# A change to a kernel

A Trainium2 kernel in Tile. Each change is traced through the code before it is run; then its result is given, and at the end why.

## The inputs

From the reference program:

~~~python
D_MODEL = 1024
BATCH = 1
SEQ = 1024
DEPTH = 2
CHUNK = 64
Q_BLOCK = 128
FOX_HEADS = 8
FOX_HEAD_DIM = 64
FOX_WIDTH = FOX_HEADS * FOX_HEAD_DIM
POOL_WINDOWS = (2, 4, 8, 16)
POOL_GROUPS = len(POOL_WINDOWS)
POOL_WIDTH = D_MODEL - FOX_WIDTH
POOL_GROUP_DIM = POOL_WIDTH // POOL_GROUPS
EVEN_IN_WIDTH = 3 * FOX_WIDTH + FOX_HEADS + POOL_WIDTH
LRU_WIDTH = D_MODEL
LRU_HEADS = 4
LRU_HEAD_DIM = LRU_WIDTH // LRU_HEADS
CONV_WIDTH = 4
LRU_C = 8.0
D_FF = -(-8 * D_MODEL // (3 * 256)) * 256
RMS_EPS = 1e-6
DEPTH_2 = 1
MLSTM_HEADS = 4
MLSTM_WIDTH = D_MODEL
MLSTM_HEAD_DIM = MLSTM_WIDTH // MLSTM_HEADS
MLSTM_CHUNK = 128
S5_WIDTH = D_MODEL // 2
S5_GROUP = 16
S5_GROUPS = S5_WIDTH // S5_GROUP
S5_STATE = 64
DT_MIN = 0.001
DT_MAX = 0.1
N_BRANCHES = 2
NORM_EPS = 1e-6
IN_TOTAL = 3 * MLSTM_WIDTH + 2 * MLSTM_HEADS + 2 * S5_WIDTH + N_BRANCHES * D_MODEL
_first_inputs = second_inputs
_narrow_inputs = second_inputs
_drawn_inputs = setup_inputs
def setup_inputs(seed=0):
    out = dict(first_inputs(seed))
    for name, value in second_inputs(seed + 1).items():
        if name != "x":
            out[name + "_2"] = value
    return out
def setup_inputs(seed=0):
    import zlib
    import numpy as np
    out = dict(_drawn_inputs(seed))
    spreads = {}
    factors = {'od_b_a': 22.238, 'od_b_x': 8.0, 'b_i_2': 3.681, 'b_glu_2': 2.885}
    for name, (base, spread) in spreads.items():
        noise = np.random.default_rng([zlib.crc32(name.encode()), seed]).standard_normal(out[name].shape)
        drawn = base * np.exp(spread * noise) if base else spread * noise
        out[name] = __import__('jax').numpy.asarray(drawn.astype(out[name].dtype))
    for name, factor in factors.items():
        out[name] = (out[name] * factor).astype(out[name].dtype)
    return out
~~~

## The kernel

This version passes the check below. Parts that the changes do not touch are left out, as marked.

~~~python
from contextlib import ExitStack
import numpy as np
import concourse.bass as bass
import concourse.tile as tile
from concourse import mybir
from concourse._compat import with_exitstack
from concourse.masks import make_identity
F32 = mybir.dt.float32
F32R = mybir.dt.float32r
BF16 = mybir.dt.bfloat16
AF = mybir.ActivationFunctionType
ALU = mybir.AluOpType
AX = mybir.AxisListType
PSUM = bass.MemoryType.PSUM
D = 1024
NT = 8
T = 512
NH = 2
FFT = 22
EPS = 1e-6
NEG = -1e30
GATE, UP, DOWN = 0, 22, 0
I32 = mybir.dt.int32
PI = 3.141592653589793
MAGIC = 12582912.0
# ... lines 26 to 32 stand in the diff
        self.nslots, self.nraw, self.nwsp, self.nt2 = slots, nraw, nwsp, nt2
        self.cp = P("const")
        self.p = P("work")
        self.pp = P("psum", space=PSUM)
        self.dp = P("dram", space=bass.MemoryType.DRAM)
        c = self.cp
        self.ident = c.tile([128, 128], F32, name="ident")
        make_identity(nc, self.ident)
        self.ones2 = c.tile([128, 2], F32, name="ones2")
        nc.vector.memset(self.ones2, 1.0)
        self.pv = c.tile([128, io["pv"].shape[1]], F32, name="pvt")
        nc.sync.dma_start(self.pv, io["pv"])
# ... lines 45 to 66 stand in the diff
    def col(self, name, k, n=1):
        o = self.io["pvmap"][name] + k
        return self.pv[:, o:o + n]
    def _t(self, shape, dt, tag, bufs, name):
        return self.p.tile(list(shape), dt, tag=tag, bufs=bufs, name=name)
    def t4(self, name, shape=(128, 2, T), dt=F32R):
        return self._t(shape, dt, "t4", self.nslots, name)
    def t2(self, name, shape=(128, T), dt=F32, tag="t2", bufs=None):
        return self._t(shape, dt, tag, bufs or self.nt2, name)
    def small(self, name, shape, dt=F32, bufs=2):
        return self._t(shape, dt, name, bufs, name)
    def ps(self, name, shape=(128, T), dt=F32):
        return self.pp.tile(list(shape), dt, tag="ps", bufs=3, name=name)
    def pa(self, name, shape=(128, T), dt=F32):
        return self.pp.tile(list(shape), dt, tag="pa", bufs=3, name=name)
    def pn(self, name, shape=(128, T), dt=F32):
        return self.pp.tile(list(shape), dt, tag="pn", bufs=2, name=name)
# ... lines 84 to 95 stand in the diff
    def mm3(self, ps, sp, xs, ks=None, wk0=0):
        nc = self.nc
        n = len(xs)
        for k in range(n):
            h, l = sp[:, 0, wk0 + k], sp[:, 1, wk0 + k]
            nc.tensor.matmul(ps, h, xs[k][:, 0], start=k == 0, stop=False)
            nc.tensor.matmul(ps, h, xs[k][:, 1], start=False, stop=False)
            nc.tensor.matmul(ps, l, xs[k][:, 0], start=False, stop=k == n - 1)
    def split(self, src, name, scale=1.0, dst=None):
        nc = self.nc
        t = dst if dst is not None else self.t4(name)
        nc.scalar.activation(t[:, 0], src, AF.Copy, scale=scale)
        if scale == 1.0:
            nc.vector.tensor_tensor(t[:, 1], src, f(t[:, 0]), ALU.subtract)
        else:
            nc.vector.scalar_tensor_tensor(t[:, 1], src, scale, f(t[:, 0]), ALU.mult, ALU.subtract)
        return t
    def sumsq(self, xs):
        acc = None
        for x in xs:
            for i in range(2):
                acc = self.sumsq_step(acc, x[:, i])
        return acc
    def sumsq_step(self, acc, src):
        nc = self.nc
        q = self.t2("sq", tag="sq", bufs=2)
        nc.scalar.activation(q, src, AF.Square)
        if acc is not None:
            nc.vector.tensor_tensor(q, q, acc, ALU.add)
        return q
    def colsum(self, ss):
        pst = self.pn("sst")
# ... lines 128 to 138 stand in the diff
        nc.vector.reciprocal(r, s)
        t = self.small("nt", [128, 4])
        nc.vector.tensor_tensor(t, v, r, ALU.mult)
        nc.vector.tensor_tensor(t, t, r, ALU.mult)
        nc.vector.tensor_scalar(t, t, -0.5, 1.5, ALU.mult, ALU.add)
        nc.vector.tensor_tensor(r, r, t, ALU.mult)
        return r
    def bcast(self, r):
        pb = self.pn("rb")
        for b in range(4):
            self.nc.tensor.transpose(pb[:, 128 * b:128 * b + 128], r[:, b:b + 1].to_broadcast([128, 128]), self.ident)
        return pb
    def norm_steps(self, x, r, gname, gi, out):
        nc = self.nc
        pb = self.bcast(r)
        for k in range(NT):
            hf = self.t2("hf", tag="hf", bufs=2)
            nc.vector.scalar_tensor_tensor(hf, x[k // 2][:, k % 2], self.col(gname, gi * NT + k), pb, ALU.mult, ALU.mult)
            xs = self.t4("xs")
            nc.scalar.activation(xs[:, 0], hf, AF.Copy)
            nc.gpsimd.tensor_tensor(xs[:, 1], hf, f(xs[:, 0]), ALU.subtract)
            out.append(xs)
            yield
    def norm_apply(self, x, r, gname, gi):
        out = []
        self.drain(self.norm_steps(x, r, gname, gi, out))
        return out
    def finish_steps(self, h, m, ss, gname, gi, stats=True):
# ... lines 167 to 169 left out
        rs = self.rstd(ss, 1.0 / D)
        yield
        pb = self.bcast(rs)
        x, s2 = self.x[h], None
        for k in range(NT):
# ... lines 175 to 178 left out
            if stats:
                s2 = self.sumsq_step(s2, xa)
# ... lines 181 to 186 left out
    def finished(self):
        self.drain(self.fin)
    def x_spill(self, h):
        self.store_x(self.xres[h], self.x[h])
        self.x[h] = None
    def x_back(self, h):
        self.x[h] = self.load_x(self.xres[h])
    def proj_out(self, w, xs):
        nc = self.nc
        m, ss = [], None
        for c in range(4):
            mt = self.t4("m", dt=F32)
            for i, sp in enumerate(self.wpair(w, c)):
                ps = self.ps("po")
                self.mm3(ps, sp, xs)
                nc.scalar.activation(mt[:, i], ps, AF.Copy)
                ss = self.sumsq_step(ss, mt[:, i])
            m.append(mt)
        return m, ss
    def ffn(self, xs, l, hook=None, groups=(6, 6, 4, 6)):
        nc, io = self.nc, self.io
        m = [self.t4("macc", dt=F32) for _ in range(4)]
        ss = None
        g0 = 0
        for gi, gn in enumerate(groups):
            hid = []
            for j in range(g0, g0 + gn, 2):
                for i in range(2):
                    pg = self.ps("pg")
                    self.mm3(pg, self.wtile(io["wg"][l, j + i]), xs)
                    th = self.t2("th")
# ... lines 218 to 224 left out
            nb = self.start(hook()) if hook and gi == len(groups) - 1 else None
            for c in range(4):
                for i, sp in enumerate(self.wpair(io["wd"][l], c, slice(g0, g0 + gn))):
                    pd = self.ps("pd")
                    self.mm3(pd, sp, hid)
                    dst = m[c][:, i]
# ... lines 231 to 234 left out
                    if gi == len(groups) - 1:
                        ss = self.sumsq_step(ss, dst)
                    self.tick()
            if nb:
                self.drain(nb)
# ... lines 240 to 248 left out
    def store_x(self, dst, x):
        for k in range(4):
            self.nc.sync.dma_start(dst[256 * k:256 * k + 256].rearrange("(i p) t -> p i t", p=128), x[k])
# ... lines 252 to 255 left out
        nc.scalar.activation(e, e, AF.Exp, scale=-1.0)
# ... lines 257 to 272 left out
        sp = self.log1p_exp(lam, [128, NT])
# ... lines 274 to 286 left out
    def conv4(self, ps, wname, bname, k, halo, first, last, name):
        nc = self.nc
        w = lambda i: self.col(wname, i * NT + k)
        y = self.t2(name)
        nc.scalar.activation(y, ps, AF.Identity, scale=w(3), bias=self.col(bname, k))
        for i in range(3):
            s = 3 - i
            nc.vector.scalar_tensor_tensor(y[:, s:], ps[:, :T - s], w(i), y[:, s:], ALU.mult, ALU.add)
            if not first:
                nc.vector.scalar_tensor_tensor(y[:, :s], halo[:, i:], w(i), y[:, :s], ALU.mult, ALU.add)
        if not last:
            nc.vector.tensor_copy(halo, ps[:, T - 3:])
        return y
    def gelu2(self, ps, name, shape=(128, T)):
# ... lines 301 to 305 left out
        nc.scalar.activation(t, t, AF.Tanh, scale=0.7978845608028654)
# ... lines 307 to 310 left out
        for i, sp in enumerate(self.wpair(self.io["od_in"], 4 + hd)):
# ... lines 312 to 320 left out
        for sp in self.wpair(self.io["od_in"], hd):
# ... lines 322 to 348 left out
        nc.scalar.activation(e, e, AF.Sqrt, scale=0.25)
# ... lines 350 to 386 left out
    def xs_store(self, xs, h):
        for k in range(NT):
            self.nc.sync.dma_start(self.xsd[h][:, k], f(xs[k]))
    def xs_load(self, h):
        out = []
        for k in range(NT):
            t = self.t4("xs")
            self.nc.sync.dma_start(f(t), self.xsd[h][:, k])
            out.append(t)
        return out
    def wcols(self, src, name, nk=8, n=8):
        nc = self.nc
        raw = self.small(name + "r", [128, nk, n])
        nc.sync.dma_start(raw, src)
        sp = self.small(name, [128, 2, nk, n], F32R)
# ... lines 402 to 411 left out
        sp = self.wcols(w, "w8")
        pf = self.pn("pf")
# ... lines 414 to 416 left out
        pt = self.pn("pft")
# ... lines 418 to 425 left out
        lf = self.log_sigmoid(x, [128, 32])
        pc = self.pn("pc")
        for b in range(4):
            nc.tensor.transpose(pc[:8, 128 * b:128 * b + 128], lf[:, 8 * b:8 * b + 8], self.ident)
        cs = self.t2("cs")
# ... lines 431 to 438 left out
        nc, io = self.nc, self.io
        c0 = h * T
        ps = self.ps("pk")
# ... lines 442 to 454 left out
        ps = self.ps("pq")
# ... lines 456 to 466 left out
        ps = self.ps("pv")
        self.mm3(ps, self.wtile(io["ev_in"][8 + g]), xs)
        vf = self.t2("vf")
        nc.scalar.activation(vf, ps, AF.Copy)
        pt = self.pa("pvt")
# ... lines 472 to 474 left out
        pt = pt.rearrange("p (a d) -> p a d", d=64)
# ... lines 476 to 479 left out
    def attn(self, Q, KV, h, out):
        nc = self.nc
        for e in range(2):
# ... lines 483 to 497 left out
            pt = self.pn("pmt")
            nc.tensor.transpose(pt[:4, :128], mx[:, 0], self.ident)
            nm = self.small("nm", [4, 128], F32R)
# ... lines 501 to 503 left out
        of = self.t2("of")
        pd = self.pn("pden")
        for e in range(2):
            po = self.pn("pout")
            acc = None
            for j in range(n):
                kt, v = KV[j // 4]
                kt, jj = kt[e], j % 4
                t0 = max(0, j - 4 * h) * 128
# ... lines 513 to 521 left out
                P = self.t4("P")[:, :, :w]
# ... lines 523 to 526 left out
                lo = lambda **k: nc.tensor.matmul(po[:64, t0:], vj[:, 0], P[:, 1], **k)
# ... lines 528 to 533 left out
                if acc is None:
                    acc = p
# ... lines 536 to 538 left out
            ac = self.split(acc, "acc")
# ... lines 540 to 552 left out
    def pool(self, xs, h, out):
        nc, io = self.nc, self.io
        pw = self.wtile(io["ev_pw"])
        for c in range(2):
            for i, sp in enumerate(self.wpair(io["ev_in"], 6 + c)):
# ... lines 558 to 570 left out
                s, lo = u, 0
                k = 1
                while k < w:
                    s2 = self.t4("us", [128, T + 16], F32)
# ... lines 575 to 587 left out
                pf = self.t2("pf")
                nc.scalar.activation(pf, pp, AF.Copy, scale=self.col("ev_pool_scale", g))
                out.append(self.split(pf, "pout"))
    def even(self, xs, h):
# ... lines 592 to 594 left out
        for g in range(4):
            for _ in self.attn_proj(xs, g, h):
                self.tick(self.TA)
            self.drain()
            K, Q, v = self.kqv
            KV = []
            if h < NH - 1:
                for i, t in enumerate((K[0], K[1], v)):
                    nc.sync.dma_start(self.kvd[h][g][i], f(t).rearrange("p a b -> p (a b)") if i < 2 else f(t).rearrange("p a l d -> p (a l d)"))
            for hh in range(h):
                t = [self.t4("kl"), self.t4("kl"), self.t4("vl", [128, 8, 2, 64])]
                for i in range(3):
                    nc.sync.dma_start(f(t[i]).rearrange("p a b -> p (a b)") if i < 2 else f(t[i]).rearrange("p a l d -> p (a l d)"), self.kvd[hh][g][i])
                KV.append((t[:2], t[2]))
            KV.append((K, v))
# ... lines 610 to 612 left out
        self.drain()
        return out + pool
    TA = 8
    def setup_b2(self):
        nc, c = self.nc, self.cp
        self.hskip = c.tile([128, NT], F32, name="hskip")
        self.hhg = c.tile([128, NT], F32, name="hhg")
        self.hbglu = c.tile([128, 4], F32, name="hbglu")
        for t, n, w in ((self.hskip, "skip_a_2", 8), (self.hhg, "head_g_2", 8), (self.hbglu, "b_glu_2", 4)):
# ... lines 622 to 634 stand in the diff
        self.s5k = [d([128, 2, 128], F32, name=f"s5k{g}") for g in range(16)]
# ... lines 636 to 642 stand in the diff
        nc = self.nc
        S = [128, 16]
        k, r, p = (self.small("sx" + s, S) for s in "krp")
        nc.vector.tensor_scalar(k, x, 1.4426950408889634, -150.0, ALU.mult, ALU.max)
        nc.vector.tensor_scalar(k, k, 130.0, MAGIC, ALU.min, ALU.add)
        nc.vector.tensor_scalar(k, k, MAGIC, None, ALU.subtract)
# ... lines 649 to 656 left out
        ki = self.small("sxi", S, I32)
# ... lines 658 to 669 left out
    def s5_tables(self):
        nc, io = self.nc, self.io
        S = [128, 16]
        V, G = nc.vector, nc.gpsimd
# ... lines 674 to 691 left out
        t0, t1 = sm("t0"), sm("t1")
# ... lines 693 to 702 left out
        cs, sn = sm("cs"), sm("sn")
        nc.scalar.activation(sn, ang, AF.Sin)
        V.scalar_tensor_tensor(t1, ang, -1.0, ang, ALU.mult, ALU.max)
        nc.scalar.activation(cs, t1, AF.Sin, scale=-1.0, bias=self.halfpi)
# ... lines 707 to 732 left out
        qr, qi, den, nr = sm("qr"), sm("qi"), sm("den"), sm("nr")
# ... lines 734 to 749 left out
        for g0 in range(0, 16, GT):
# ... lines 751 to 768 left out
            for gi in range(GT):
# ... lines 770 to 779 left out
                pt = self.pn("s5pt", [128, 2, 128])
# ... lines 781 to 790 left out
                kf = self.t2("s5kf", [128, 128])
# ... lines 792 to 800 left out
        for g0 in range(0, 16, 2):
# ... lines 802 to 805 left out
            for k in range(8):
# ... lines 807 to 810 left out
                G.tensor_tensor(tm[0], R[:, :, 0, s], er, ALU.mult)
                G.tensor_tensor(tm[1], R[:, :, 1, s], ei, ALU.mult)
                G.tensor_tensor(R[:, :, 0, d], tm[0], tm[1], ALU.subtract)
                G.tensor_tensor(tm[0], R[:, :, 0, s], ei, ALU.mult)
                G.tensor_tensor(tm[1], R[:, :, 1, s], er, ALU.mult)
                G.tensor_tensor(R[:, :, 1, d], tm[0], tm[1], ALU.add)
                if k % 2:
                    yield
            for i in range(2):
                nc.sync.dma_start(self.s5r[g0 + i], R[:, i])
            yield
    def s5_in(self, xs, h):
        nc, io = self.nc, self.io
        for c in range(2):
            for i, sp in enumerate(self.wpair(io["w2_in"], 12 + c)):
                ps = self.ps("pub")
                self.mm3(ps, sp, xs)
                v = ps.rearrange("p (b j) -> p j b", j=4)
                u = self.t4("ub", [128, 2, 4, 128])
# ... lines 830 to 835 stand in the diff
        for gt in range(16):
            k, q = gt // 4, 32 * (gt % 4)
            UW = self.t4("s5UW", [128, 2, 512])
# ... lines 839 to 843 left out
            RM = self.t4("s5RM", [128, 2, 2, 256], F32)
            R, m3 = RM[:, 0], RM[:, 1]
            nc.sync.dma_start(R, self.s5r[gt])
            yield
            px = self.pn("s5px", [128, 2, 256])
# ... lines 849 to 852 left out
            co = R[:, 0:1].to_broadcast([128, 2, 256])
            si = R[:, 1:2].to_broadcast([128, 2, 256])
            mp = self.t4("s5mp", [128, 2, 2, 256], F32)
# ... lines 856 to 872 left out
            OK = self.t4("s5OK", [128, 2, 512])
# ... lines 874 to 877 left out
            yield
            py = self.pn("s5py", [128, 256])
            mm = nc.tensor.matmul
            mm(py, K[:, 0], U[:, 0], start=True, stop=False)
            mm(py, K[:, 0], U[:, 1], start=False, stop=False)
            mm(py, K[:, 1], U[:, 0], start=False, stop=False)
            for c in range(2):
                mm(py, O[:, c, 0], s[:, c, 0], start=False, stop=False)
                mm(py, O[:, c, 0], s[:, c, 1], start=False, stop=False)
                mm(py, O[:, c, 1], s[:, c, 0], start=False, stop=c == 1)
            y = self.gelu2(py, "s5y", [128, 256])
            for i in range(4):
                nc.sync.dma_start(self.yd[k][q:q + 32, i], y[32 * i:32 * i + 32])
            yield
    def mgates(self, xs, h):
# ... lines 893 to 1006 stand in the diff
            sb = slice(t0, t0 + 128)
            px = self.pa("mpx")[:, :w]
            for e in range(2):
                mm(px, ks[e][:, 0, sb], qs[e][:, 0, t0:], start=e == 0, stop=False)
# ... lines 1011 to 1105 stand in the diff
        yn, ys = [], []
        for k in range(4):
            t = self.t2("y5", [128, 4, 128])
            nc.sync.dma_start(t, self.yd[k][:, :, 128 * h:128 * h + 128])
            y = self.t2("y5n")
            G.tensor_scalar(y.rearrange("p (b i) -> p i b", i=4), t, 1.0, 0.0, ALU.mult, ALU.add)
            yn.append(y)
            ys.append(self.split(y, "y5s", 0.5))
        yb = []
        for c in range(2):
            wz = self.wpair(io["w2_in"], 14 + c)
            wg = self.wpair(io["w2_glu"], c)
            for i in range(2):
                k = 2 * c + i
                ps = self.ps("pzb")
                self.mm3(ps, wz[i], xs)
                z = self.t2("zb")
                nc.scalar.activation(z, ps, AF.Tanh, scale=0.5)
                V.scalar_tensor_tensor(z, z, 1.0, ps, ALU.add, ALU.mult)
                pg = self.ps("pgl")
                self.mm3(pg, wg[i], ys)
                t = self.t2("glu")
                nc.scalar.activation(t, pg, AF.Tanh, scale=0.5, bias=self.hbglu[:, k:k + 1])
# ... lines 1129 to 1134 stand in the diff
            pr = []
            for i in range(2):
                ps = self.ps("pg1")
                self.mm3(ps, w1[i], xs)
                t = self.t2("g1")
                nc.scalar.activation(t, ps, AF.Tanh, scale=0.5)
                pa = self.ps("pya")
# ... lines 1142 to 1147 stand in the diff
                self.mm3(ps, w2[i], xs)
                t = self.t2("g2")
                nc.scalar.activation(t, ps, AF.Tanh, scale=0.5)
                pb = self.ps("pyb")
                self.mm3(pb, wb[i], yb)
# ... lines 1153 to 1186 stand in the diff
        self.x, self.r = [None, None], [None, None]
        def load(h):
            self.x[h] = self.load_x(io["x"][:, h * T:h * T + T])
        def norm(h, gname, gi, out):
            return self.norm_steps(self.x[h], self.r[h], gname, gi, out)
        def first(h):
            load(h)
            t = self.x[h]
            return self.norm_apply(t, self.rstd(self.sumsq(t), 1.0 / D), "mix_pre_g", 0)
        xs[0] = first(0)
        for h in range(NH):
# ... lines 1198 to 1200 left out
            else:
                self.finished()
                xs[0] = self.norm_apply(self.x[0], self.r[0], "ffn_pre_g", 0)
            m, ss = self.proj_out(io["ev_out"], y)
            load(h)
            self.finish(h, m, ss, "mix_post_g", 0)
        def ffn(l, h, g, groups=(6, 6, 4, 6)):
# ... lines 1208 to 1211 left out
            m, ss = self.ffn(xs[h], l, hook, groups)
# ... lines 1213 to 1216 left out
        bg = self.start(self.s5_tables())
# ... lines 1218 to 1221 left out
        self.drain(bg)
        y, st = [[], []], {}
        for h in range(NH):
            for hd in range(4):
                if hd or not h:
                    self.odd_conv(xs[h], h, hd, st)
                    self.odd_gate(xs[h], hd, st)
                if h == 0 and hd == 1:
                    self.finished()
                    xs[1] = []
                    nb = self.start(norm(1, "mix_pre_g", 1, xs[1]))
                self.odd_rec(h, hd, st, y[h])
            if h == 0:
                self.drain(nb)
                self.x_spill(1)
                st = {}
                self.odd_conv(xs[1], 1, 0, st)
                self.odd_gate(xs[1], 0, st)
            else:
                self.finished()
                xs[0] = self.norm_apply(self.x[0], self.r[0], "ffn_pre_g", 1)
                self.x_spill(0)
            m, ss = self.proj_out(io["od_out"], y[h])
            self.x_back(h)
            self.finish(h, m, ss, "mix_post_g", 1)
        ffn(1, 0, ("ffn_pre_g", 1))
# ... lines 1248 to 1261 stand in the diff
    net.setup_l0()
    net.setup_l1()
    net.setup_b2()
    net.run(out)
def _blocks(w, c=128):
    k, n = w.shape
    return np.ascontiguousarray(w.reshape(k // 128, 128, n // c, c).transpose(2, 1, 0, 3))
def _pack(vecs):
    cols, m, o = [], {}, 0
    for name, v in vecs:
        a = np.asarray(v).reshape(-1, 128).T
        cols.append(a); m[name] = o; o += a.shape[1]
    return np.ascontiguousarray(np.concatenate(cols, 1)), m
def _layout(i):
# ... lines 1276 to 1278 left out
    V = [(n, a[n]) for n in ("mix_pre_g", "mix_post_g", "ffn_pre_g", "ffn_post_g", "ev_pool_scale", "od_conv_w", "od_conv_b", "od_b_a", "od_b_x", "od_lam",
         "norm_pre_g_2", "conv_w_2", "conv_b_2", "head_g_2", "skip_a_2", "b_glu_2", "norm_post_g_2")]
# ... lines 1281 to 1289 left out
    st = np.stack
# ... lines 1291 to 1302 left out
def kernel(**inputs):
# ... lines 1304 to 1308 left out
    arrays, io = {}, {"pvmap": pvmap}
    for name, a in lay.items():
        arrays[f"in_{name}_dram"] = a
        io[name] = nc.dram_tensor(f"in_{name}_dram", a.shape, mybir.dt.from_np(a.dtype), kind="ExternalInput").ap()
# ... lines 1313 to 1317 left out
~~~

## The check

Each version is built for the chip and then run in the instruction-level simulator with its race detector on. The run must end, and the outputs must be finite and agree with the reference within bounds. A version can fail by a data race, a semaphore race, a deadlock, NaN or inf, wrong values, a read of memory that it has not written, or a refusal by the build. The simulator fills memory that was never written with NaN and refuses most reads of bytes that still belong to an earlier tile. Tile gives a tile its slot at its first write; tiles of one tag take their slots in the order in which the code first writes them, while other ready work may be reordered; a deadlock over slots is found when the kernel is built.

## Change 1, to the kernel above

~~~diff
--- before.py
+++ after.py
@@ -26,7 +26,7 @@
 def f(ap):
     return ap.bitcast(F32)
 class Model:
-    def __init__(self, ctx, tc, io, slots=29, nraw=3, nwsp=4, nt2=14):
+    def __init__(self, ctx, tc, io, slots=29, nraw=2, nwsp=4, nt2=16):
         self.tc, self.nc, self.io = tc, tc.nc, io
         nc = self.nc
         P = lambda name, bufs=1, **k: ctx.enter_context(tc.tile_pool(name=name, bufs=bufs, **k))
@@ -45,22 +45,23 @@
         self.setup()
     bg = ()
     def tick(self, n=1):
-        for g in list(self.bg):
-            for _ in range(n):
-                if next(g, StopIteration) is StopIteration:
-                    self.bg.remove(g)
+        for e in list(self.bg):
+            e[2] += n * e[1]
+            while e[2] >= 1:
+                e[2] -= 1
+                if next(e[0], self) is self:
+                    self.bg.remove(e)
                     break
     def drain(self, g=None):
         if g is None:
             while self.bg:
                 self.tick()
-        else:
-            for _ in g:
-                pass
-            if g in self.bg:
-                self.bg.remove(g)
-    def start(self, g):
-        self.bg = list(self.bg) + [g]
+            return
+        for _ in g:
+            pass
+        self.bg = [e for e in self.bg if e[0] is not g]
+    def start(self, g, rate=1):
+        self.bg = list(self.bg) + [[g, rate, 0]]
         return g
     def setup(self):
         pass
@@ -84,12 +85,11 @@
     def wtile(self, src):
         nc = self.nc
         nk = src.shape[1]
-        raw = self.p.tile([128, 8, 128], F32, tag="raw", bufs=self.nraw, name="raw")
-        nc.sync.dma_start(raw[:, :nk], src)
+        raw = self.p.tile([128, 8, 128], F32, tag="raw", bufs=self.nraw, name="raw")[:, :nk]
+        nc.sync.dma_start(raw, src)
         sp = self.p.tile([128, 2, 8, 128], F32R, tag="wsp", bufs=self.nwsp, name="wsp")
-        s = raw[:, :nk]
-        nc.gpsimd.tensor_scalar(sp[:, 0, :nk], s, 1.0, 0.0, ALU.mult, ALU.add)
-        nc.vector.tensor_tensor(sp[:, 1, :nk], s, f(sp[:, 0, :nk]), ALU.subtract)
+        nc.gpsimd.tensor_scalar(sp[:, 0, :nk], raw, 1.0, 0.0, ALU.mult, ALU.add)
+        nc.vector.tensor_tensor(sp[:, 1, :nk], raw, f(sp[:, 0, :nk]), ALU.subtract)
         return sp
     def wpair(self, arr, c, ks=slice(None)):
         return [self.wtile(arr[2 * c + i][:, ks]) for i in range(2)]
@@ -128,11 +128,14 @@
         for b in range(4):
             self.nc.tensor.matmul(pst[:, 2 * b:2 * b + 2], ss[:, 128 * b:128 * b + 128], self.ones2, start=True, stop=True)
         return pst
-    def rstd(self, ss, inv_n, eps=EPS):
+    def rstd(self, ss, inv_n, eps=None):
         nc = self.nc
         pst = self.colsum(ss)
         v = self.small("nv", [128, 4])
-        nc.vector.tensor_scalar(v, pst[:, 0:8:2], inv_n, eps, ALU.mult, ALU.add)
+        if eps is None:
+            nc.vector.tensor_scalar(v, pst[:, 0:8:2], inv_n, EPS, ALU.mult, ALU.add)
+        else:
+            nc.vector.scalar_tensor_tensor(v, pst[:, 0:8:2], inv_n, eps, ALU.mult, ALU.add)
         s = self.small("nsq", [128, 4])
         nc.scalar.activation(s, v, AF.Sqrt)
         r = self.small("nr", [128, 4], bufs=4)
@@ -622,13 +625,11 @@
             nc.vector.tensor_scalar(t, self.col(n, 0, w), 0.5, None, ALU.mult)
         self.c_halo = c.tile([128, NT, 3], F32, name="c_halo")
         self.m_carry = c.tile([4, 1], F32, name="m_carry")
-        self.ncol = c.tile([128, 4, 2, 2], F32R, name="ncol")
-        self.ones_r = c.tile([128, 128], F32R, name="ones_r")
-        nc.vector.memset(f(self.ones_r), 1.0)
+        self.ncol = c.tile([128, 4, 2, 2], F32, name="ncol")
         self.halfpi = c.tile([128, 1], F32, name="halfpi")
         nc.vector.memset(self.halfpi, PI / 2)
         d = self.dp.tile
-        self.mrow = [d([4, 3, T], F32, name=f"mrow{h}") for h in range(NH)]
+        self.mrow = [d([4, 2, T], F32, name=f"mrow{h}") for h in range(NH)]
         self.cst = [d([128, 2, 2, 256], F32, name=f"cst{i}") for i in range(4)]
         self.s5w = [d([128, 2, 2, 128], F32, name=f"s5w{g}") for g in range(16)]
         self.s5o = [d([128, 2, 2, 128], F32, name=f"s5o{g}") for g in range(16)]
@@ -636,7 +637,7 @@
         self.s5r = [d([128, 2, 256], F32, name=f"s5r{g}") for g in range(16)]
         self.ubd = [d([128, 2, 4, 256], F32, name=f"ubd{k}") for k in range(4)]
         self.yd = [d([128, 4, 256], F32, name=f"yd{k}") for k in range(4)]
-        self.oad = [d([128, NT, 2, T], F32, name=f"oad{h}") for h in range(NH)]
+        self.oad = [d([128, NT, T], F32, name=f"oad{h}") for h in range(NH)]
         self.xres = [d([D, T], F32, name=f"xres{h}") for h in range(NH)]
         self.rho4 = c.tile([128, 16], F32, name="rho4")
     def exp_acc(self, x):
@@ -830,6 +831,7 @@
                 nc.scalar.activation(u[:, 0], v, AF.Copy)
                 nc.vector.tensor_tensor(u[:, 1], v, f(u[:, 0]), ALU.subtract)
                 nc.sync.dma_start(self.ubd[2 * c + i][:, :, :, 128 * h:128 * h + 128], f(u))
+                self.tick(3)
     def s5_main(self):
         nc = self.nc
         V, G = nc.vector, nc.gpsimd
@@ -893,114 +895,166 @@
         nc = self.nc
         V = nc.vector
         x = self.rows8(xs, self.io["w2_if"], self.col("b_if_2", 0)[:8])
+        yield
         x3 = x.rearrange("p (b e) -> p b e", e=8)
         lf = self.log_sigmoid(x3[:, :, 4:8], [128, 4, 4])
         ig = self.small("mig", [128, 4, 4])
         V.tensor_copy(ig, x3[:, :, 0:4])
-        pf, pi = self.pn("mpf"), self.pn("mpi")
+        yield
+        pf = self.pn("mpf")
         for b in range(4):
-            s = slice(128 * b, 128 * b + 128)
-            nc.tensor.transpose(pf[:4, s], lf[:, b], self.ident)
-            nc.tensor.transpose(pi[:4, s], ig[:, b], self.ident)
+            nc.tensor.transpose(pf[:4, 128 * b:128 * b + 128], lf[:, b], self.ident)
         cb = self.t2("mcb")
         V.tensor_tensor_scan(cb[:4], self.ones2[:4, :1].to_broadcast([4, T]), pf[:4], 0.0, ALU.mult, ALU.add)
+        yield
+        pi = self.pn("mpi")
+        for b in range(4):
+            nc.tensor.transpose(pi[:4, 128 * b:128 * b + 128], ig[:, b], self.ident)
         A = self.t2("mA")
         V.tensor_tensor(A[:4], pi[:4], cb[:4], ALU.subtract)
+        M = self.t2("mM")
+        V.tensor_tensor_scan(M[:4], A[:4], A[:4], -3.0e38 if h == 0 else self.m_carry, ALU.max, ALU.max)
+        nm = self.t2("mnm")
+        V.scalar_tensor_tensor(nm[:4], cb[:4], -1.0, M[:4], ALU.mult, ALU.subtract)
+        yield
         pa = self.pn("mpa")
         for b in range(4):
-            nc.tensor.transpose(pa[:, 4 * b:4 * b + 4], A[:4, 128 * b:128 * b + 128], self.ident[:4, :4])
+            for i, t in enumerate((A, nm)):
+                nc.tensor.transpose(pa[:, 16 * i + 4 * b:16 * i + 4 * b + 4], t[:4, 128 * b:128 * b + 128], self.ident[:4, :4])
+        pa = pa[:, :32].rearrange("p (i b e) -> p i b e", i=2, e=4)
         ac = self.small("macol", [128, 4, 4])
-        V.tensor_copy(ac, pa[:, :16].rearrange("p (b e) -> p b e", e=4))
-        M = self.t2("mM")
-        V.tensor_tensor_scan(M[:4], A[:4], A[:4], -3.0e38 if h == 0 else self.m_carry, ALU.max, ALU.max)
+        V.tensor_copy(ac, pa[:, 0])
+        em = self.small("mem", [128, 4, 4])
+        nc.scalar.activation(em, pa[:, 1], AF.Exp)
         rows = self.t4("mrows", [4, 2, T], F32)
         V.tensor_scalar(rows[:, 0], M[:4], -1.0, None, ALU.mult)
-        V.scalar_tensor_tensor(rows[:, 1], cb[:4], -1.0, M[:4], ALU.mult, ALU.subtract)
         if h:
-            V.tensor_scalar(A[:4], M[:4], -1.0, self.m_carry, ALU.mult, ALU.add)
-            nc.sync.dma_start(self.mrow[h][:, 2], A[:4])
+            V.tensor_scalar(rows[:, 1], M[:4], -1.0, self.m_carry, ALU.mult, ALU.add)
         else:
+            V.tensor_copy(rows[:, 1], rows[:, 0])
             V.tensor_tensor(self.m_carry, cb[:4, T - 1:], M[:4, T - 1:], ALU.add)
-        nc.sync.dma_start(self.mrow[h][:, :2], rows)
-        return ac
-    def mhead(self, xs, ac, hd, h):
+        nc.sync.dma_start(self.mrow[h], rows)
+        self.mg = (ac, em)
+    def mconv(self, xs, h, hd):
+        nc = self.nc
+        c2, cs, us = [], [], []
+        for i, sp in enumerate(self.wpair(self.io["w2_in"], hd)):
+            k = 2 * hd + i
+            ps = self.ps("mpu")
+            self.mm3(ps, sp, xs)
+            us.append(self.split(ps, "mus"))
+            y = self.conv4(ps, "conv_w_2", "conv_b_2", k, self.c_halo[:, k], h == 0, h == NH - 1, "mc")
+            th = self.t2("mth", tag="hf", bufs=2)
+            nc.scalar.activation(th, y, AF.Tanh, scale=0.5)
+            nc.vector.scalar_tensor_tensor(y, th, 1.0, y, ALU.add, ALU.mult)
+            c2.append(y)
+            cs.append(self.split(y, "mcs", 0.5))
+            self.tick()
+        return dict(c2=c2, cs=cs, us=us)
+    def mout(self, xs, hd, st):
+        st["o"] = []
+        for sp in self.wpair(self.io["w2_in"], 8 + hd):
+            ps = self.ps("mpo")
+            self.mm3(ps, sp, xs)
+            th = self.t2("mto")
+            self.nc.scalar.activation(th, ps, AF.Tanh, scale=0.5)
+            st["o"].append(th)
+            self.tick()
+    def mz(self, xs, hd, st):
+        st["z"] = []
+        for sp in self.wpair(self.io["w2_in"], 4 + hd):
+            ps = self.ps("mpz")
+            self.mm3(ps, sp, xs)
+            th = self.t2("mtz")
+            self.nc.scalar.activation(th, ps, AF.Tanh, scale=0.5)
+            self.nc.vector.scalar_tensor_tensor(th, th, 1.0, ps, ALU.add, ALU.mult)
+            st["z"].append(th)
+            self.tick()
+    def mattn(self, h, hd, st):
         nc, io = self.nc, self.io
-        V, G = nc.vector, nc.gpsimd
-        rb = self.t4("mrb", [128, 2, T], F32)
-        nc.sync.dma_start(rb, self.mrow[h][hd:hd + 1, 0:2].to_broadcast([128, 2, T]))
+        V, G, mm = nc.vector, nc.gpsimd, nc.tensor.matmul
+        ac, em = self.mg
+        c2, cs, us = st["c2"], st["cs"], st["us"]
+        rb = self.t2("mrb")
+        nc.sync.dma_start(rb, self.mrow[h][hd:hd + 1, 0].to_broadcast([128, T]))
+        wqkv = self.wpair(io["w2_qkv"], hd)
         if h:
             it = self.t2("mit")
-            nc.sync.dma_start(it, self.mrow[h][hd, 2:3].to_broadcast([128, T]))
+            nc.sync.dma_start(it, self.mrow[h][hd:hd + 1, 1].to_broadcast([128, T]))
             nc.scalar.activation(it, it, AF.Exp)
             C = self.t4("mC", [128, 2, 2, 256])
             nc.sync.dma_start(f(C), self.cst[hd])
-        c2, cs, us = [], [], []
-        for i, sp in enumerate(self.wpair(io["w2_in"], hd)):
-            k = 2 * hd + i
-            ps = self.ps("mpu")
-            self.mm3(ps, sp, xs)
-            y = self.conv4(ps, "conv_w_2", "conv_b_2", k, self.c_halo[:, k], h == 0, h == NH - 1, "mc")
-            us.append(self.split(ps, "mus"))
-            th = self.t2("mth")
-            nc.scalar.activation(th, y, AF.Tanh, scale=0.5)
-            V.scalar_tensor_tensor(y, th, 1.0, y, ALU.add, ALU.mult)
-            c2.append(y)
-            cs.append(self.split(y, "mcs", 0.5))
-            self.tick()
-        wqkv = self.wpair(io["w2_qkv"], hd)
-        qs, qi, ks = [], [], []
-        kf, vf = [], []
+        yield
+        qs, qi, ks, qf, kf, vf = [], [], [], [], [], []
         for i in range(2):
-            ps = self.ps("mpq")
+            ps = self.pa("mpq")
             self.mm3(ps, wqkv[i], cs, wk0=0)
             qs.append(self.split(ps, "mqs"))
             if h:
-                qf = self.t2("mqf")
-                V.tensor_tensor(qf, ps, it, ALU.mult)
-                qi.append(self.split(qf, "mqi"))
+                qf.append(self.t2("mqf"))
+                V.tensor_tensor(qf[i], ps, it, ALU.mult)
+                qi.append(self.split(qf[i], "mqi"))
+            yield
         for i in range(2):
-            ps = self.ps("mpk")
+            ps = self.pa("mpk")
             self.mm3(ps, wqkv[i], cs, wk0=2)
             ks.append(self.split(ps, "mks", 0.0625))
             if not h:
-                t = self.t2("mkf")
-                nc.scalar.activation(t, ps, AF.Copy, scale=0.0625)
-                kf.append(t)
+                kf.append(self.t2("mkf"))
+                nc.scalar.activation(kf[i], ps, AF.Copy, scale=0.0625)
+            yield
+        for i in range(2):
+            ps = self.pa("mpv")
+            self.mm3(ps, wqkv[i], us, wk0=4)
+            vf.append(self.t2("mvf", tag="hf", bufs=2))
+            nc.scalar.activation(vf[i], ps, AF.Copy)
+            yield
+        def turned(src, p, name):
+            pt = self.pa(name, [128, 2, 256])
+            for b in range(2):
+                for i in range(2):
+                    s = 256 * p + 128 * b
+                    nc.tensor.transpose(pt[:, b, 128 * i:128 * i + 128], src[i][:, s:s + 128], self.ident)
+            return pt
+        vs, kw, kacc = [], [], None
         if not h:
-            kw, kacc = self.mkeys(hd, kf, ac, rb)
-        self.tick()
-        for i in range(2):
-            ps = self.ps("mpv")
-            self.mm3(ps, wqkv[i], us, wk0=4)
-            t = self.t2("mvf")
-            nc.scalar.activation(t, ps, AF.Copy)
-            vf.append(t)
-        vs = []
-        for b in range(4):
-            pt = self.pa("mpt", [128, 256])
-            for i in range(2):
-                nc.tensor.transpose(pt[:, 128 * i:128 * i + 128], vf[i][:, 128 * b:128 * b + 128], self.ident)
-            v = self.t2("mv", [128, 2, 256], F32R)
-            vs.append(self.split(pt, "mv", dst=v))
+            ws = self.small("mws", [128, 4])
+            nc.scalar.activation(ws, ac[:, :, hd], AF.Exp, bias=rb[:, T - 1:])
+            for p in range(2):
+                pt = turned(kf, p, "mkt")
+                t = self.t2("mkw", [128, 2, 256])
+                for b in range(2):
+                    nc.scalar.activation(t[:, b], pt[:, b], AF.Copy, scale=ws[:, 2 * p + b:2 * p + b + 1])
+                kw.append(self.split(t, "mkws", dst=self.t4("mkws", [128, 2, 2, 256])))
+                if p:
+                    G.tensor_tensor(kacc, kacc, t, ALU.add)
+                else:
+                    kacc = t
+                yield
+        for p in range(2):
+            pt = turned(vf, p, "mvt")
+            vs.append(self.split(pt, "mv", dst=self.t4("mv", [128, 2, 2, 256])))
+            yield
         if not h:
-            self.mstate(hd, kw, kacc, vs)
-        self.tick()
-        pd = self.pn("mpd")
-        pnum = [self.ps("mpn") for _ in range(2)]
-        mm = nc.tensor.matmul
-        if h:
-            for d in range(2):
-                s = slice(128 * d, 128 * d + 128)
-                for e in range(2):
-                    mm(pnum[d], C[:, e, 0, s], qi[e][:, 0], start=e == 0, stop=False)
-                    mm(pnum[d], C[:, e, 0, s], qi[e][:, 1], start=False, stop=False)
-                    mm(pnum[d], C[:, e, 1, s], qi[e][:, 0], start=False, stop=False)
-            nb = lambda e, l: self.ncol[:, hd, e, l:l + 1].to_broadcast([128, 128])
+            C = self.t4("mCw", [128, 2, 2, 256])
             for e in range(2):
-                mm(pd, nb(e, 0), qi[e][:, 0], start=e == 0, stop=False)
-                mm(pd, nb(e, 0), qi[e][:, 1], start=False, stop=False)
-                mm(pd, nb(e, 1), qi[e][:, 0], start=False, stop=False)
-        acc = None
+                s = slice(128 * e, 128 * e + 128)
+                pc = self.pa("mpc", [128, 256])
+                for b in range(4):
+                    k, v = kw[b // 2][:, :, b % 2, s], vs[b // 2][:, :, b % 2]
+                    mm(pc, k[:, 0], v[:, 0], start=b == 0, stop=False)
+                    mm(pc, k[:, 0], v[:, 1], start=False, stop=False)
+                    mm(pc, k[:, 1], v[:, 0], start=False, stop=b == 3)
+                self.split(pc, "mC", dst=C[:, e])
+                yield
+            pn = self.pn("mpnn", [128, 2, 2])
+            for e in range(2):
+                for b in range(2):
+                    mm(pn[:, e], kacc[:, b, 128 * e:128 * e + 128], self.ones2, start=b == 0, stop=b == 1)
+            V.tensor_copy(self.ncol[:, hd], pn)
+            nc.sync.dma_start(self.cst[hd], f(C))
+            yield
+        S, acc = [], None
         for j in range(4):
             t0 = 128 * j
             w = T - t0
@@ -1011,95 +1065,64 @@
                 mm(px, ks[e][:, 0, sb], qs[e][:, 1, t0:], start=False, stop=False)
                 mm(px, ks[e][:, 1, sb], qs[e][:, 0, t0:], start=False, stop=e == 1)
             dm = self.t2("mdm")[:, :w]
-            nc.scalar.activation(dm, rb[:, 0, t0:], AF.Exp, bias=ac[:, j, hd:hd + 1])
+            nc.scalar.activation(dm, rb[:, t0:], AF.Exp, bias=ac[:, j, hd:hd + 1])
             G.affine_select(dm[:, :128], dm[:, :128], pattern=[[1, 128]], compare_op=ALU.is_ge, fill=0.0, base=0, channel_multiplier=-1)
             V.tensor_tensor(dm, px, dm, ALU.mult)
-            S = self.t4("mS")[:, :, :w]
-            nc.scalar.activation(S[:, 0], dm, AF.Copy)
-            V.tensor_tensor(S[:, 1], dm, f(S[:, 0]), ALU.subtract)
-            for d in range(2):
-                s = slice(128 * d, 128 * d + 128)
-                st = j == 0 and not h
-                mm(pnum[d][:, t0:], vs[j][:, 0, s], S[:, 0], start=st, stop=False)
-                mm(pnum[d][:, t0:], vs[j][:, 0, s], S[:, 1], start=False, stop=False)
-                mm(pnum[d][:, t0:], vs[j][:, 1, s], S[:, 0], start=False, stop=j == 3)
+            if j < 3:
+                s2 = self.t4("mS")
+            st2 = s2[:, :, :w] if j < 3 else s2[:, :, 256:384]
+            nc.scalar.activation(st2[:, 0], dm, AF.Copy)
+            V.tensor_tensor(st2[:, 1], dm, f(st2[:, 0]), ALU.subtract)
+            S.append(st2)
             if acc is None:
                 acc = dm
             else:
                 G.tensor_tensor(acc[:, t0:], acc[:, t0:], dm, ALU.add)
-            self.tick()
-        ap = self.split(acc, "macc")
-        mm(pd, self.ones_r, ap[:, 0], start=not h, stop=False)
-        mm(pd, self.ones_r, ap[:, 1], start=False, stop=True)
-        rc = self.t2("mrc")
-        nc.scalar.activation(rc, pd, AF.Abs)
-        nc.scalar.activation(rb[:, 1], rb[:, 1], AF.Exp)
-        V.tensor_tensor(rc, rc, rb[:, 1], ALU.max)
-        V.reciprocal(rc, rc)
-        hn = []
+            yield
+        hn, ss = [], None
+        for d in range(2):
+            s = slice(128 * d, 128 * d + 128)
+            po = self.pa("mpn")
+            if h:
+                for e in range(2):
+                    mm(po, C[:, e, 0, s], qi[e][:, 0], start=e == 0, stop=False)
+                    mm(po, C[:, e, 0, s], qi[e][:, 1], start=False, stop=False)
+                    mm(po, C[:, e, 1, s], qi[e][:, 0], start=False, stop=False)
+            for j in range(4):
+                v = vs[j // 2][:, :, j % 2, s]
+                o = po[:, 128 * j:]
+                mm(o, v[:, 0], S[j][:, 0], start=j == 0 and not h, stop=False)
+                mm(o, v[:, 0], S[j][:, 1], start=False, stop=False)
+                mm(o, v[:, 1], S[j][:, 0], start=False, stop=j == 3)
+            t = self.t2("mh")
+            V.scalar_tensor_tensor(t, st["o"][d], 1.0, po, ALU.add, ALU.mult)
+            hn.append(t)
+            ss = self.sumsq_step(ss, t)
+            yield
+        pd = self.pn("mpd", [128, 4, 2])
+        for b in range(4):
+            s = slice(128 * b, 128 * b + 128)
+            mm(pd[:, b], acc[:, s], self.ones2, start=True, stop=not h)
+            if h:
+                for e in range(2):
+                    mm(pd[:, b], qf[e][:, s], self.ncol[:, hd, e], start=False, stop=e == 1)
+        w = self.small("mw", [128, 4])
+        nc.scalar.activation(w, pd[:, :, 0], AF.Abs)
+        V.tensor_tensor(w, w, em[:, :, hd], ALU.max)
+        V.tensor_tensor(w, w, w, ALU.mult)
+        V.tensor_scalar(w, w, EPS, 1e-36, ALU.mult, ALU.max)
+        yield
+        yield
+        rs = self.rstd(ss, 0.25 / 256, w)
+        yield
+        pb = self.bcast(rs)
         for i in range(2):
-            t = self.t2("mh")
-            V.tensor_tensor(t, pnum[i], rc, ALU.mult)
-            hn.append(t)
-        ss = None
-        for i, sp in enumerate(self.wpair(io["w2_in"], 8 + hd)):
-            ps = self.ps("mpo")
-            self.mm3(ps, sp, xs)
-            th = self.t2("mto")
-            nc.scalar.activation(th, ps, AF.Tanh, scale=0.5)
-            V.scalar_tensor_tensor(hn[i], th, 1.0, hn[i], ALU.add, ALU.mult)
-            ss = self.sumsq_step(ss, hn[i])
-            self.tick()
-        pb = self.bcast(self.rstd(ss, 0.25 / 256))
-        out = []
-        for i, sp in enumerate(self.wpair(io["w2_in"], 4 + hd)):
             k = 2 * hd + i
             V.scalar_tensor_tensor(hn[i], hn[i], self.hhg[:, k:k + 1], pb, ALU.mult, ALU.mult)
             V.scalar_tensor_tensor(hn[i], c2[i], self.hskip[:, k:k + 1], hn[i], ALU.mult, ALU.add)
-            ps = self.ps("mpz")
-            self.mm3(ps, sp, xs)
-            th = self.t2("mtz")
-            nc.scalar.activation(th, ps, AF.Tanh, scale=0.5)
-            V.scalar_tensor_tensor(th, th, 1.0, ps, ALU.add, ALU.mult)
-            V.tensor_tensor(th, th, hn[i], ALU.mult)
-            out.append(self.split(th, "moa", 0.5))
-            self.tick()
-        return out
-    def mkeys(self, hd, kf, ac, rb):
-        nc = self.nc
-        G = nc.gpsimd
-        ws = self.small("mws", [128, 4])
-        nc.scalar.activation(ws, ac[:, :, hd], AF.Exp, bias=rb[:, 0, T - 1:])
-        kw, acc = [], None
-        for b in range(4):
-            pt = self.pa("mkt", [128, 256])
-            for i in range(2):
-                nc.tensor.transpose(pt[:, 128 * i:128 * i + 128], kf[i][:, 128 * b:128 * b + 128], self.ident)
-            t = self.t2("mkw", [128, 256])
-            nc.scalar.activation(t, pt, AF.Copy, scale=ws[:, b:b + 1])
-            kw.append(self.split(t, "mkws", dst=self.t2("mkws", [128, 2, 256], F32R)))
-            if acc is None:
-                acc = t
-            else:
-                G.tensor_tensor(acc, acc, t, ALU.add)
-        return kw, acc
-    def mstate(self, hd, kw, acc, vs):
-        nc = self.nc
-        V = nc.vector
-        C = self.t4("mCw", [128, 2, 2, 256])
-        for e in range(2):
-            s = slice(128 * e, 128 * e + 128)
-            pc = self.pa("mpc", [128, 256])
-            for b in range(4):
-                nc.tensor.matmul(pc, kw[b][:, 0, s], vs[b][:, 0], start=b == 0, stop=False)
-                nc.tensor.matmul(pc, kw[b][:, 0, s], vs[b][:, 1], start=False, stop=False)
-                nc.tensor.matmul(pc, kw[b][:, 1, s], vs[b][:, 0], start=False, stop=b == 3)
-            self.split(pc, "mC", dst=C[:, e])
-            pn = self.pn("mpnn", [128, 2])
-            nc.tensor.matmul(pn, acc[:, s], self.ones2, start=True, stop=True)
-            nc.scalar.activation(self.ncol[:, hd, e, 0:1], pn[:, :1], AF.Copy)
-            V.tensor_tensor(self.ncol[:, hd, e, 1:2], pn[:, :1], f(self.ncol[:, hd, e, 0:1]), ALU.subtract)
-        nc.sync.dma_start(self.cst[hd], f(C))
+            V.tensor_tensor(hn[i], st["z"][i], hn[i], ALU.mult)
+            nc.sync.dma_start(self.oad[h][:, k], hn[i])
+            yield
     def merge(self, xs, oa, h):
         nc, io = self.nc, self.io
         V, G = nc.vector, nc.gpsimd
@@ -1129,6 +1152,7 @@
                 V.scalar_tensor_tensor(t, t, 1.0, yn[k], ALU.add, ALU.mult)
                 V.tensor_tensor(t, t, z, ALU.mult)
                 yb.append(self.split(t, "yb", 0.125))
+                self.tick()
         out = []
         for c in range(4):
             w1, wa = self.wpair(io["w2_in"], 16 + c), self.wpair(io["w2_ao"], c)
@@ -1142,6 +1166,7 @@
                 self.mm3(pa, wa[i], oa)
                 V.scalar_tensor_tensor(t, t, 1.0, pa, ALU.add, ALU.mult)
                 pr.append(t)
+                self.tick()
             w2, wb = self.wpair(io["w2_in"], 20 + c), self.wpair(io["w2_bo"], c)
             for i in range(2):
                 ps = self.ps("pg2")
@@ -1153,34 +1178,65 @@
                 V.scalar_tensor_tensor(t, t, 1.0, pb, ALU.add, ALU.mult)
                 V.tensor_tensor(t, t, pr[i], ALU.add)
                 out.append(self.split(t, "mrg", 0.5))
+                self.tick()
         return out
-    def block2(self, xs_fn, dst):
+    TH = 18
+    def block2(self, xsA, norm, dst):
         io = self.io
-        xs = [None, None]
+        xs = [xsA, []]
+        self.s5_in(xs[0], 0)
+        self.xs_store(xs[0], 0)
+        st = self.mconv(xs[0], 0, 0)
+        g = self.start(self.mgates(xs[0], 0))
+        self.mout(xs[0], 0, st)
+        self.finished()
+        nb = self.start(norm(xs[1]), 4)
+        self.drain(nb)
+        self.x_spill(1)
+        self.s5_in(xs[1], 1)
+        self.xs_store(xs[1], 1)
+        self.drain(g)
+        self.start(self.s5_main(), 1.5)
+        a = b = ()
         for h in range(NH):
-            xs[h] = xs_fn(h)
-            self.s5_in(xs[h], h)
-            if h:
-                self.xs_store(xs[h], h)
-        self.start(self.s5_main())
-        for h in range(NH):
-            if h:
-                xs[h] = self.xs_load(h)
-            ac = self.mgates(xs[h], h)
             for hd in range(4):
-                for i, t in enumerate(self.mhead(xs[h], ac, hd, h)):
-                    self.nc.sync.dma_start(self.oad[h][:, 2 * hd + i], f(t))
+                units = 2 * ("o" not in st) + 2 + 2 * (hd < 3 or h == 0)
+                self.drain(a)
+                a, b = b, self.start(self.mattn(h, hd, st), self.TH / units)
+                new = None
+                if "o" not in st:
+                    self.mout(xs[h], hd, st)
+                if hd < 3:
+                    new = self.mconv(xs[h], h, hd + 1)
+                if "z" not in st:
+                    self.mz(xs[h], hd, st)
+                if hd == 3 and h == 0:
+                    xs[1] = self.xs_load(1)
+                    g = self.start(self.mgates(xs[1], 1))
+                    new = self.mconv(xs[1], 1, 0)
+                    self.drain(g)
+                st = new
+        self.drain()
+        for h in (1, 0):
+            if h == 0:
+                xs[0] = self.xs_load(0)
             oa = []
             for k in range(NT):
-                self.drain() if k == 0 else None
-                oa.append(self.t4("oa"))
-                self.nc.sync.dma_start(f(oa[k]), self.oad[h][:, k])
+                raw = self.t2("oar")
+                self.nc.sync.dma_start(raw, self.oad[h][:, k])
+                t = self.t4("oa")
+                self.nc.gpsimd.tensor_scalar(t[:, 0], raw, 0.5, 0.0, ALU.mult, ALU.add)
+                self.nc.vector.scalar_tensor_tensor(t[:, 1], raw, 0.5, f(t[:, 0]), ALU.mult, ALU.subtract)
+                oa.append(t)
             mg = self.merge(xs[h], oa, h)
+            if h == 0:
+                self.finished()
+                self.store_x(dst[:, T:], self.x[1])
             m, ss = self.proj_out(io["w2_o"], mg)
             self.x_back(h)
             self.finish(h, m, ss, "norm_post_g_2", 0, stats=False)
-            self.finished()
-            self.store_x(dst[:, h * T:h * T + T], self.x[h])
+        self.finished()
+        self.store_x(dst[:, :T], self.x[0])
     def run(self, out):
         io = self.io
         xs = [None, None]
@@ -1248,14 +1304,7 @@
         self.x_spill(1)
         ffn(1, 1, ("norm_pre_g_2", 0))
         self.x_spill(0)
-        def second(h):
-            if h == 0:
-                return xs[0]
-            self.finished()
-            xs[1] = self.norm_apply(self.x[1], self.r[1], "norm_pre_g_2", 0)
-            self.x_spill(1)
-            return xs[1]
-        self.block2(second, out)
+        self.block2(xs[0], lambda o: norm(1, "norm_pre_g_2", 0, o), out)
 @with_exitstack
 def tile_model(ctx: ExitStack, tc: tile.TileContext, io, out):
     net = Model(ctx, tc, io)
~~~

### Trace

1. Hunks in order.
- `__init__`: `raw` 3→2 slots, `t2` 14→16.
- `tick/drain/start`: entries become `[g, rate, credit]`.
- `wtile`: `raw` sliced once.
- `rstd`: `eps` may be a [128,4] tile.
- `setup_b2`: `ncol` F32, `ones_r` removed, `mrow` 2 rows, `oad` unsplit.
- `s5_in`, `merge`: ticks added.
- `mgates`: generator, new `nm`, `em`, `self.mg`; tag `pn`.
- `mhead` becomes `mconv`, `mout`, `mz`, `mattn`; tags `pa`, `pn`, `hf`, `sq`, `t2`, `t4`.
- `block2`, `run`: two `mattn` in flight, merge order (1, 0).

2. SBUF per partition: `raw` −4096 B, `t2` +4096 B, `ones_r` −512 B, `mem` +128 B, `mw` +64 B. The total shrinks. `mkw` [128,2,256] is 2048 B, a `t2` slot; `turned` output is 2048 B, one bank.

3. Are names set before `mattn` uses them? Step n runs to the n-th yield.
- h=0: loads 1, q 2–3, k 4–5, v 6–7, `kw` 8–9, `vs` 10–11, C 12–13, `ncol` 14, S 15–18, `st["o"]` 19–20, `pd` 21, `rstd` 23, `st["z"]` 24–25.
- h=1: `vs` 8–9, S 10–13, `o` 14–15, `rstd` 18, `z` 19–20.
- rate × units = 18, so a head's own ticks stop at step 18; `z` is first read after `mz` has ended.
- (1,0): rate 3, `mout` is ticks 1–2, step 14 is tick 5. (1,3): rate 4.5, step 14 is tick 4.
- `self.mg`: `self.drain(g)` precedes (0,0). (0,3) takes `ac, em` in `mout`'s first tick, before `mgates(xs[1], 1)` starts; `macol` and `mem` have 2 slots.

4. First readers of memory.
- `mrow[0]`: row 1 is filled by `tensor_copy(rows[:, 1], rows[:, 0])`, so the DMA reads written bytes. `mrow[1]` is stored before `self.drain(g)` returns at (0,3).
- `cst[hd]`, `ncol[:, hd]`: step 14 of (0,hd), which precedes any h=1 head. `tensor_copy(self.ncol[:, hd], pn)` fills all [2,2].
- `oad[h][:, k]`: k = 0..7 written, `self.drain()` precedes the reloads.
- `xsd[0]`: `xs_store(xs[0], 0)` precedes `xs_load(0)`; its declaration is left out.
- `norm(xs[1])` reads `self.r[1]` after `self.finished()`.

5. Can `hf` (2 slots) deadlock? Head (0,1), rate 3: tick 2 writes `vf[0]`; `mconv` i=0 takes the other slot for `mth` and frees it; tick 3 writes `vf[1]`; `mconv` i=1 asks for a third. `vf[0]` is freed by the `mvt` transposes of steps 10–11, later in the code. Those need two `pa` slots. The earlier `mkt` tiles are freed by `mkw` writes that precede this `mth`; the older head's `mpn` ended in tick 1. Both `mvt` fit in 3 slots without their `mv` split, which queues behind `mcs`. The transposes run ahead and `mth` gets its slot. For h=1, steps 7–9 share a tick; for (0,0) and (0,3) no `mth` falls between steps 7 and 11.

6. Other small tags.
- `wsp` 4: `wqkv` lives steps 1–7 beside one `wpair`, total 4.
- `sq` 2: (0,3) releases `ss` at step 23, tick 2 of (1,0); the younger head starts squaring at tick 5.
- `pn` 2: `pb` spans steps 24–25 and the younger head's `mpnn` is step 14, three ticks or more later. `mpd` is consumed within its step. `s5px` takes the second slot; its lifetime is left out.
- `t2` 16: (0,2) tick 2: older `c2`, `z`, `hn` 6, younger `c2`, `o`, `rb`, `kf` 7, next `mc` 1 = 14. At `drain(g)` in (0,3): 6 + `acc` 1 + new `c2` 2 + `cb, A, M, nm` 4 = 13.

7. `t4`, 29 slots.
- (1,0) step 12: `xs` 8, next `cs/us` 4, `qs, ks, qi` 6, C 1, `mv` 2, `mS` 3 = 24. Printed `s5_main` tiles are `UW, RM, mp, OK`: 28. Step 13 frees `qs, ks` with no new `t4` tile. Further S5 tiles may be in left-out lines.
- merge h=0: `m` 4, `x[1]` 4, `xs` 8, `oa` 8, `ys` 4 = 28, `yb[0]` = 29. Does `yb[1]` block for ever? The four `ys` are freed by the last `pgl` matmul, which needs no `yb` tile, and `m[0]` by `finish_steps` k=0,1, issued by merge's ticks. The finish steps use `pn` and `small` tiles; the `zb` and `glu` writes ahead of them need only `ps`, `raw`, `wsp` and `t2` slots, not `yb[1]`. The loop body at 175–178 is left out; the printed `x, s2 = self.x[h], None` names no new `t4` tile.
- Output phase: 8 + 8 + `yb` 4 + `x[1]` 4 = 24, leaving five `mrg`. `store_x(dst[:, T:], self.x[1])` needs no slot and depends only on the finish steps, so it runs ahead and frees four more.

8. PSUM groups. The Trainium skill, PSUM — Partial Sum Buffer, states that a starting matmul clears the written-bits of the whole bank on the quadrants it writes, so two open groups there that both start corrupt each other. `pd[:, b]`: start on `acc`, two `qf`/`ncol` adds, stop, then b+1 starts; the data of b stays. `pn[:, e]`: b=0 start, b=1 stop, then e=1. `po`: j=0 (or `C`, e=0) starts over all 512 columns and later j add to `128*j:`. Each group closes before the next opens. The same page says matmuls complete in program order. `pa` in `mgates` is read by VectorE and ScalarE through one tile, whose same-bank pair Tile orders.

9. Shapes and operands. `split` into [128,2,2,256]: `t[:, 0]` is [128,2,256], matching `pt` and `mkw`. `kw[b // 2][:, :, b % 2, s]` is hi/lo × 128 columns for block b = 2p+b. j=2 uses `s2[:, :, :256]`, j=3 uses `256:384`: disjoint. In the changed lines GpSimd touches only `kacc`, `t`, `acc`, `dm`, `raw` and `sp`, all SBUF. Every new VectorE op has at most one PSUM input. `acc`, `qf`, `kacc`, `ncol`, `ones2` are all F32. `kacc` is updated after the split of the same tile has read it, a tracked dependency.

10. Arithmetic. Old: u = (th+1)·num/w, w = max(|den|, exp(−cb−M)), scaled by (ss·0.25/256 + EPS)^−½. New: t = w·u and v = w²·(ss_u·0.25/256 + EPS), so t·v^−½ is the same value. `nm` equals the old `rows[:, 1]`, transposed so that `em[:, b, hd]` has time on partitions, like `pd[:, b]` and `colsum`. den = column sums of `acc` plus qf·n, with n = `kacc` summed over p, then b. `it` reads row 1 = −M + `m_carry`, the old row 2. The 0.5 on `moa` moved to the reload. The floor `1e-36` keeps v positive; w² overflows only if the stabiliser cb+M falls below about −44, whereas cb+M is at least the current input gate for that position.

11. Weighing. No certain fault follows from the printed lines. The possible one is a slot deadlock on `t4`: 28 of 29 in h=1, and the merge of h=0, where progress rests on the `store_x` of `x[1]` running ahead. The riskiest new access is the third `hf` request, `mth` while both `vf` live, closed by `pt = self.pa(name, [128, 2, 256])` finding two free banks. The forecast is a pass, with a build-time deadlock as the next most likely outcome.

Verdict before the run: it passes the check (chance of passing: 66 in 100).

### Result

The version passed the check.

## Why change 1 passed

A near version deadlocked:

~~~text
DeadlockException: Deadlock detected!
Tile mvf_19100 (needed by I-19101, InstActivation from kernel.py::1017) is waiting for a slot of tag 't2' of pool 'work' (bufs=14); all of that tag's slots are held by mc_18203, mc_18259, mc_18721, mc_18799, mkf_19079, mkf_19091, mrb_18741, mrb_18958, mto_18304, mto_18370, mto_18902, mto_19013, mtz_18429, mtz_18489.
Tile mkt_19208 (needed by I-19209, InstMatmult from kernel.py::1024) is waiting for a slot of tag 'pa' of pool 'psum' (bufs=3); all of that tag's slots are held by mpv_19093, mpv_19197, mpx_19183.
[cut]
~~~

From that version to this one (the hunks that bear on the fault; 6 others are left out):

~~~diff
--- before.py
+++ after.py
@@ -27,9 +27,9 @@
     return ap.bitcast(F32)
 class Model:
-    def __init__(self, ctx, tc, io, slots=30, nwsp=5, nt2=14):
+    def __init__(self, ctx, tc, io, slots=29, nraw=2, nwsp=4, nt2=16):
         self.tc, self.nc, self.io = tc, tc.nc, io
         nc = self.nc
         P = lambda name, bufs=1, **k: ctx.enter_context(tc.tile_pool(name=name, bufs=bufs, **k))
-        self.nslots, self.nwsp, self.nt2 = slots, nwsp, nt2
+        self.nslots, self.nraw, self.nwsp, self.nt2 = slots, nraw, nwsp, nt2
         self.cp = P("const")
         self.p = P("work")
@@ -1014,5 +1007,5 @@
             ps = self.pa("mpv")
             self.mm3(ps, wqkv[i], us, wk0=4)
-            vf.append(self.t2("mvf"))
+            vf.append(self.t2("mvf", tag="hf", bufs=2))
             nc.scalar.activation(vf[i], ps, AF.Copy)
             yield
@@ -1188,4 +1181,5 @@
                 self.tick()
         return out
+    TH = 18
     def block2(self, xsA, norm, dst):
         io = self.io
@@ -1198,5 +1192,4 @@
         self.finished()
         nb = self.start(norm(xs[1]), 4)
-        self.mz(xs[0], 0, st)
         self.drain(nb)
         self.x_spill(1)
@@ -1205,7 +1198,10 @@
         self.drain(g)
         self.start(self.s5_main(), 1.5)
+        a = b = ()
         for h in range(NH):
             for hd in range(4):
-                self.start(self.mattn(h, hd, st), 3)
+                units = 2 * ("o" not in st) + 2 + 2 * (hd < 3 or h == 0)
+                self.drain(a)
+                a, b = b, self.start(self.mattn(h, hd, st), self.TH / units)
                 new = None
                 if "o" not in st:
~~~

The weak place is the overlap of two `mattn` heads on tags `t2` and `pa`. The deciding rule is the check's own: slots of one tag are given in code order, at first write. The counts come from the code and the message.

In the near version 14 tiles hold `t2`: four `mc`, four `mto`, two `mtz`, two `mrb`, two `mkf`. `mvf_19100` needs a fifteenth. `mkf` is freed by the `mkt` transposes, but `mkt_19208` needs `pa`, held by `mpv_19093`, `mpv_19197` and `mpx_19183`. The `mpv` banks wait for their `mvf` copies. `mpx` is read only by `V.tensor_tensor(dm, px, dm, ALU.mult)`, and `dm` is `mdm`, a `t2` tile that comes after `mvf_19100` in code order.

The ids fit heads (0,0) and (0,1). With the early `self.mz(xs[0], 0, st)` and rate 3, head (0,0) got two ticks, six steps, before the next head began, and kept seven tiles.

Three things break the cycle here:
- `self.t2("mvf", tag="hf", bufs=2)` lets `mpv` drain without a `t2` slot.
- `self.TH / units` with `TH = 18` and the early `mz` removed brings each head to step 18 before the next starts. The older head then holds no `mpx`, and at most six `t2` tiles when the younger writes its first `mvf`: 13 with the younger head's seven, plus S5's.
- `nt2=16` adds two slots.

Each alone: not run. The near deadlock was found at build, so no program existed. The simulator pass settles nothing about the chip.

The trace in hindsight. Steps 3, 5 and 6 decided it: 18 steps per head, `hf` freed by the `mvt` transposes, `t2` at 14 of 16.

False in step 6: `mpnn` "three ticks or more later". Behind a rate-3 head, step 25 is tick 3 and step 14 is tick 5: two ticks. The 14 of step 6 is an upper bound, not the count at tick 2: the next `mc` is written after that tick, in which the older head's step 24 makes the last use of `c2[0]`, `z[0]` and `hn[0]`. False in step 10: "overflows only if the stabiliser". `w` also takes `|pd|`, so a denominator above about 1.8e19 overflows too.

Step 6's `t2` and `pn` counts and step 7's `t4` counts rested on left-out lines of `s5_main`, `gelu2` and `finish_steps`. The build settles those slot doubts, `t4` included. Step 11 ranked `t4` first; the near run failed on `t2` with `pa`.

To carry over. When generator phases are overlapped by tick rate, work out which step the older one has reached, count live tiles per tag at each first write, and check that every copy that frees a PSUM bank can get its SBUF slot without waiting on a tile that needs that bank.
